# A change to a kernel

A Trainium2 kernel in raw Bass. Each change is traced through the code before it is run; then its result is given, and at the end why.

## The inputs

From the reference program:

~~~python
D_MODEL = 1024
BATCH = 1
SEQ = 512
DEPTH = 2
MEM_LEN = 256
EPS = 1e-6
ROPE_THETA = 500000.0
Q_BLOCK = 128
DIFF_HEADS = 8
DIFF_HEAD_DIM = 64
DIFF_V_DIM = 2 * DIFF_HEAD_DIM
DIFF_ROT_DIM = DIFF_HEAD_DIM // 4
DIFF_QK_WIDTH = DIFF_HEADS * 2 * DIFF_HEAD_DIM
DIFF_V_WIDTH = DIFF_HEADS * DIFF_V_DIM
DIFF_LAMBDA_STD = 0.1
MLA_HEADS = 8
MLA_Q_LORA = 512
MLA_KV_LORA = 256
MLA_NOPE_DIM = 64
MLA_ROPE_DIM = 32
MLA_V_DIM = 64
MLA_QK_DIM = MLA_NOPE_DIM + MLA_ROPE_DIM
MLA_V_WIDTH = MLA_HEADS * MLA_V_DIM
CROSS_HEADS = 4
CROSS_HEAD_DIM = 128
CROSS_WIDTH = CROSS_HEADS * CROSS_HEAD_DIM
N_BRANCHES = 3
FFN_HIDDEN = -(-8 * D_MODEL // (3 * 256)) * 256
IN_SIZES = (DIFF_QK_WIDTH, DIFF_QK_WIDTH, DIFF_V_WIDTH, MLA_Q_LORA, MLA_KV_LORA, MLA_ROPE_DIM, CROSS_WIDTH, N_BRANCHES * D_MODEL)
IN_COLS = sum(IN_SIZES)
IN_SPLIT_POINTS = tuple(sum(IN_SIZES[:j + 1]) for j in range(len(IN_SIZES) - 1))
kernel_name = "hybrid_diffattn_mla_memxattn_gated_trunk"
def setup_inputs(seed: int = 0) -> dict:
    key = jax.random.key(seed)
    ks = iter(jax.random.split(key, 32))
    def w(shape):
        return jax.random.normal(next(ks), shape, jnp.float32) * (shape[-2] ** -0.5)
    def gain(shape):
        return 1.0 + 0.02 * jax.random.normal(next(ks), shape, jnp.float32)
    x = jax.random.normal(next(ks), (BATCH, SEQ, D_MODEL), jnp.float32)
    mem = jax.random.normal(next(ks), (BATCH, MEM_LEN, D_MODEL), jnp.float32)
    offsets = jax.random.randint(next(ks), (BATCH, 1), 0, 1024, dtype=jnp.int32)
    positions = offsets + jnp.arange(SEQ, dtype=jnp.int32)[None, :]
    return {
        "x": x,
        "mem": mem,
        "positions": positions,
        "attn_norm_w": gain((DEPTH, D_MODEL)),
        "w_in": w((DEPTH, D_MODEL, IN_COLS)),
        "diff_lambda": DIFF_LAMBDA_STD * jax.random.normal(next(ks), (DEPTH, 4, DIFF_HEAD_DIM), jnp.float32),
        "diff_subln_w": gain((DEPTH, DIFF_V_DIM)),
        "w_o_diff": w((DEPTH, DIFF_V_WIDTH, D_MODEL)),
        "mla_q_norm_w": gain((DEPTH, MLA_Q_LORA)),
        "mla_w_uq": w((DEPTH, MLA_Q_LORA, MLA_HEADS * MLA_QK_DIM)),
        "mla_kv_norm_w": gain((DEPTH, MLA_KV_LORA)),
        "mla_w_ukv": w((DEPTH, MLA_KV_LORA, MLA_HEADS * (MLA_NOPE_DIM + MLA_V_DIM))),
        "w_o_mla": w((DEPTH, MLA_V_WIDTH, D_MODEL)),
        "mem_norm_w": gain((DEPTH, D_MODEL)),
        "w_mem_kv": w((DEPTH, D_MODEL, 2 * CROSS_WIDTH)),
        "w_o_cross": w((DEPTH, CROSS_WIDTH, D_MODEL)),
        "w_out": w((DEPTH, D_MODEL, D_MODEL)),
        "ffn_norm_w": gain((DEPTH, D_MODEL)),
        "w_gate_up": w((DEPTH, D_MODEL, 2 * FFN_HIDDEN)),
        "w_down": w((DEPTH, FFN_HIDDEN, D_MODEL)),
        "final_norm_w": gain((D_MODEL,)),
    }
def setup_inputs(seed=0):
    import zlib
    import numpy as np
    out = dict(_drawn_inputs(seed))
    spreads = {}
    factors = {'attn_norm_w': 2.793,
     'diff_subln_w': 4.478,
     'mla_q_norm_w': 8.0,
     'mla_kv_norm_w': 8.0,
     'mem_norm_w': 8.0,
     'ffn_norm_w': 2.901,
     'final_norm_w': 2.949}
    for name, (base, spread) in spreads.items():
        noise = np.random.default_rng([zlib.crc32(name.encode()), seed]).standard_normal(out[name].shape)
        drawn = base * np.exp(spread * noise) if base else spread * noise
        out[name] = __import__('jax').numpy.asarray(drawn.astype(out[name].dtype))
    for name, factor in factors.items():
        out[name] = (out[name] * factor).astype(out[name].dtype)
    return out
~~~

## The kernel

This version passes the check below. Parts that the changes do not touch are left out, as marked.

~~~python
import math
from contextlib import ExitStack
import numpy as np
import concourse.bass as bass
from concourse import mybir
F32 = mybir.dt.float32
F32R = mybir.dt.float32r
BF16 = mybir.dt.bfloat16
I32 = mybir.dt.int32
ACT = mybir.ActivationFunctionType
ALU = mybir.AluOpType
AX = mybir.AxisListType
P = 128
D = 1024
SEQ = 512
MEM = 256
DEPTH = 2
# ... lines 18 to 20 left out
NT = SEQ // P
NM = MEM // P
HEADS = 8
CROSS = 4
ROT_D, ROT_M = 16, 32
Q_LORA, KV_LORA = 512, 256
# ... lines 27 to 46 left out
CAUSAL = NT * (NT + 1) // 2 * P
G_ATTN, G_FFN, G_MEM, G_Q, G_KV, G_SUB, G_LAM, G_N = 0, 8, 16, 24, 28, 30, 31, 32
GAIN_COLS = DEPTH * G_N + KD
def q_off(t):
    return P * t * (t + 1) // 2
def k_off(j):
    return P * (NT * j - j * (j - 1) // 2)
class Tally:
    def __init__(self, sem, by, before=1, **stages):
        self.sem, self.by, self.start, total = sem, by, {}, 0
        for name, (per, steps) in stages.items():
            self.start[name] = (total, per)
            total += per * steps
        self.total, self.before = total, before
    def at(self, layer, stage, step=0, k=0):
        base, per = self.start[stage]
        return layer * self.total + step * per + (self.before + base + k)
    def index(self, layer, stage, step=0, k=0):
        base, per = self.start[stage]
        return layer * self.total + step * per + (base + k)
    def end(self, layers):
        return self.before + layers * self.total
def build_trunk(nc, x, mem, x_rows, positions, w_in, w_ckv, diff_lambda, w_o_diff, mla_w_uq, mla_w_ukv, w_o_mla, w_mem_kv,
                w_o_cross, w_out, w_gate_up, w_down, gain_cols, out, table_scratch, x_scratch, gate_scratch, rstd_scratch, v_scratch, c_scratch, q_latent, r_latent, k_latent):
    ctx = ExitStack()
    with ctx:
        def sem(name):
            return ctx.enter_context(nc.semaphore(name))
# ... lines 75 to 116 left out
        stat = {k: [here(f"{n}_{k}", [P, NT]) for n in ("top", "bias", "total", "inv")]
# ... lines 118 to 126 left out
        def at(name, offset, shape, dt=F32):
            return nc.alloc_sbuf_tensor_at(name, shape, dt, offset=base + offset)
# ... lines 129 to 143 left out
        T = 56 * KB
        p_a = at("p_a", T, [P, CAUSAL])
# ... lines 146 to 239 left out
        exp_done = Tally(sem("exp_done"), "act", C=(4, CROSS), B=(12, HEADS))
        prob_ready = Tally(sem("prob_ready"), "ve", C=(1, CROSS), B=(2, HEADS))
# ... lines 242 to 267 left out
        gate_stored = [Tally(sem(f"gate_stored{b}"), "act", A=(16, 1), Z=((0, 16)[b], 1), B=(16, HEADS - 1), L=((48, 32)[b], 1)) for b in range(2)]
        gate_n_stored = Tally(sem("gate_n_stored"), "act", N=(32, 1))
        gate_loaded = [Tally(sem(f"gate_loaded{b}"), "act", E=(96, 2)) for b in range(2)]
        gate_scaled = Tally(sem("gate_scaled"), "ve", E=(12, 2))
        mla_ready = Tally(sem("mla_ready"), "ve", Z=(3, 1))
        diff_ready = Tally(sem("diff_ready"), "ve", B=(2, HEADS))
        qk_hi = Tally(sem("qk_hi"), "act", B=(6, HEADS))
        qk_split = Tally(sem("qk_split"), "ve", B=(2, HEADS))
        x_stored = Tally(sem("x_stored"), "act", N1=(64, 1))
        x_loaded = Tally(sem("x_loaded"), "act", E=(16, 1))
        SSQ = dict(N1=(1, 1), A=(1, 1), B=(1, HEADS), N2=(1, 1))
        ssq_full = Tally(sem("ssq_full"), "pe", **SSQ)
        ssq_read = Tally(sem("ssq_read"), "act", **SSQ)
        rms_ready = Tally(sem("rms_ready"), "act", **SSQ)
        SQ = dict(C=(1, CROSS), F=(4, 2), H=(2, 4))
        sum_high = Tally(sem("sum_high"), "act", A=(1, 1), N2=(1, 1))
        sum_split = Tally(sem("sum_split"), "ve", A=(1, 1), N2=(1, 1))
        tile_ready = Tally(sem("tile_ready"), "ve", **SQ)
        sq_done = Tally(sem("sq_done"), "act", **SQ)
        sq_added = Tally(sem("sq_added"), "ve", 2, **SQ)
        rstd_done = Tally(sem("rstd_done"), "ve", N1=(1, 1))
        rstd_stored = Tally(sem("rstd_stored"), "act", N=(16, 1))
        rstd_loaded = Tally(sem("rstd_loaded"), "act", A=(16, 1))
        kv_done = Tally(sem("kv_done"), "pe", A=(3, 1))
        kv_squared = Tally(sem("kv_squared"), "act", A=(4, 1))
        kv_meaned = Tally(sem("kv_meaned"), "ve", A=(1, 1))
        kv_rooted = Tally(sem("kv_rooted"), "act", A=(2, 1))
        kv_ready = Tally(sem("kv_ready"), "ve", Z=(NT, 1))
        kv_flipped = Tally(sem("kv_flipped"), "pe", Z=(3, 1))
        a_squared = Tally(sem("a_squared"), "act", B=(2, HEADS))
        inv_ready = Tally(sem("inv_ready"), "ve", B=(1, HEADS))
        p_scaled = Tally(sem("p_scaled"), "act", B=(1, HEADS))
        a_added = Tally(sem("a_added"), "ve", B=(1, HEADS))
        a_high = Tally(sem("a_high"), "act", B=(1, HEADS))
        a_split = Tally(sem("a_split"), "ve", B=(1, HEADS))
        NORM = dict(A=(QT + KVT, 1), F=(4, 2), H=(2, 4))
        pair_ready = Tally(sem("pair_ready"), "ve", A=(QT, 1), F=(4, 2), H=(2, 4))
        pair_hi = Tally(sem("pair_hi"), "act", KD + 1, **NORM)
        pair_lo = Tally(sem("pair_lo"), "ve", KD + 1, **NORM)
        gl_ready = Tally(sem("gl_ready"), "ve", N1=(1, 1))
        mem_loaded = Tally(sem("mem_loaded"), "act", H=(32, 1))
        memh_hi = Tally(sem("memh_hi"), "act", N1=(KD, 1))
        memh_lo = Tally(sem("memh_lo"), "ve", N1=(KD, 1))
        outs_split_hi = Tally(sem("outs_split_hi"), "act", E=(16, 1))
        outs_split = Tally(sem("outs_split"), "ve", E=(16, 1))
        sig_ready = Tally(sem("sig_ready"), "act", E=(12, 2))
        od_used = Tally(sem("od_used"), "ve", E=(4, 2))
        om_used = Tally(sem("om_used"), "ve", E=(4, 2))
        oc_used = Tally(sem("oc_used"), "ve", E=(4, 2))
        mix_ready = Tally(sem("mix_ready"), "ve", E=(4, 2))
        mix_split_hi = Tally(sem("mix_split_hi"), "act", E=(4, 2))
        mix_split = Tally(sem("mix_split"), "ve", E=(4, 2))
        HID = dict(G=(2, FT // 2))
        gate_read = Tally(sem("gate_read"), "ve", **HID)
        silu_sig = Tally(sem("silu_sig"), "act", **HID)
        gate_used = Tally(sem("gate_used"), "ve", **HID)
        hid_ready = Tally(sem("hid_ready"), "ve", **HID)
        hid_split_hi = Tally(sem("hid_split_hi"), "act", **HID)
        hid_split = Tally(sem("hid_split"), "ve", **HID)
        const_step, const_ready = sem("const_step"), sem("const_ready")
        in_gain, in_mem, in_pos, in_lam = (sem(n) for n in ("in_gain", "in_mem", "in_pos", "in_lam"))
        in_x_row = [sem(f"in_x_row{t}") for t in range(NT)]
        in_x = [sem(f"in_x{quarter}") for quarter in range(4)]
        pre_act = sem("pre_act")
        pre_chain = sem("pre_chain")
        pre_vec, tables_stored, rope_ready = (sem(n) for n in ("pre_vec", "tables_stored", "rope_ready"))
        x_squared, x_rooted, x_root_ready, mem_squared, mem_added, mem_summed, mem_rooted, mem_sum_full, mem_rstd_done = (
            sem(n) for n in ("x_squared", "x_rooted", "x_root_ready", "mem_squared", "mem_added", "mem_summed", "mem_rooted", "mem_sum_full", "mem_rstd_done"))
# ... lines 336 to 341 stand in the diff
        tallies = [
            sq_done, sq_added, sum_high, sum_split, slot_hi, slot_done, tile_done, uq_copied, uq_split, ur_copied, ur_split, k_nope_copied, k_nope_split, q_stored, k_stored, latent_loaded, mv_high, mv_split, low_copied, om_done, score_full, bias_ready,
            exp_done, prob_ready, flip_full, flip_hi, flip_read, att_full, att_read, kv_copied,
            mla_ready, diff_ready, qk_hi, qk_split, x_stored, x_loaded, mem_loaded, xq_copied, v_copied, v_flipped, v_stored, v_loaded, v_high, v_split, xq_high, xq_split, xk_high, xk_split, c_flipped, c_stored, c_loaded, c_high, c_split, gate_copied, *gate_stored, gate_n_stored,
            *gate_loaded, gate_scaled, ssq_full, ssq_read, rms_ready, tile_ready, rstd_done, rstd_stored, rstd_loaded, kv_done,
            kv_squared, kv_meaned, kv_rooted, kv_ready, kv_flipped, a_squared, inv_ready, p_scaled, a_added, a_high, a_split, pair_ready, pair_hi, pair_lo, gl_ready, memh_hi, memh_lo,
            outs_split_hi, outs_split, sig_ready, od_used, om_used, oc_used, mix_ready,
            mix_split_hi, mix_split, gate_read, silu_sig, gate_used, hid_ready, hid_split_hi, hid_split,
            vec_step,
        ]
        def ring(stage, s, e=0):
            first, per = slot_done.start[stage]
            return (first + e * per + s) % 4
        def of_head(n, k):
            return ("Z", 0, (8, 0, 7)[k]) if n == 0 else ("B", n - 1, (0, 1, 3)[k])
        V, Q, K = range(3)
        def flip_of(h, k):
            return flip[k % 2]
        def half_of(h):
            return slice(64 * (h % 2), 64 * (h % 2) + 64)
        def rope_of(h):
            return slice(ROPE_M * (h % 4), ROPE_M * (h % 4) + ROPE_M)
        def start_counts(engine, by, started=()):
            for t in tallies:
                if t.by == by and t not in started:
                    engine.sem_inc(t.sem, 1)
        block = ctx.enter_context(nc.Block())
        @block.sync
        def _(sp):
            def load_x(quarter):
                k = slice(quarter * 2, (quarter + 1) * 2)
                sp.dma_start(xT[:, k, :], x[:, k, :]).then_inc(in_x[quarter], 16)
            def load_x_row(t):
                sp.dma_start(x_row[:, t, :], x_rows[:, t, :]).then_inc(in_x_row[t], 16)
            load_x(0)
            def slot(l, stage, step, s, *parts):
                sp.wait_ge(slot_lo.sem, slot_lo.at(l, stage, step, s - 1))
                assert len(parts) == 2
                half = ring(stage, s, step if stage == "B" else 0) % 2
                for col, src in parts:
                    sp.dma_start(raw[half][:, col:col + src.shape[1]], src).then_inc(raw_full[half], 16)
            def tiles(w, l, k0, k1, tile, width=P):
                v = w[l:l + 1, bass.ds(tile, 1), :, k0 * width:k1 * width]
                return v.rearrange("a t p c -> (a t p) c")
            def whole(w, l, tile):
                return (0, tiles(w, l, 0, 4, tile)), (4 * P, tiles(w, l, 4, 8, tile))
            def cross_slots(l, i):
                slot(l, "C", i, 0, *whole(w_in, l, i + (T_XQ + 1)))
                slot(l, "C", i, 1, *whole(w_mem_kv, l, i + 1))
                slot(l, "C", i, 2, *whole(w_mem_kv, l, i + (CROSS + 1)))
                slot(l, "C", i, 3, *whole(w_in, l, i + (T_CQ + 1)))
            def two_tiles(l, tile):
                return (0, tiles(mla_w_uq, l, 0, QT, tile)), (QT * P, tiles(mla_w_uq, l, 0, QT, tile + 1))
            def wide(l, half):
                return (0, tiles(mla_w_ukv, l, 0, 1, half, 512)), (512, tiles(mla_w_ukv, l, 1, 2, half, 512))
            def gate(l, i):
                return whole(w_in, l, T_GATE + i)
            def store_values(l, h):
                sp.wait_ge(v_flipped.sem, v_flipped.at(l, "B", h, 1))
                sp.wait_ge(v_loaded.sem, v_loaded.at(l, "B", h))
                sp.dma_start(v_scratch[h % 2, :, :], v_turned[:, :]).then_inc(v_stored.sem, 16)
            def load_values(l, h):
                sp.wait_ge(v_stored.sem, v_stored.at(l, "B", h, 16))
                sp.wait_ge(att_full.sem, att_full.at(l, "B", h - 1))
                blocks = v_scratch[h % 2, :, :].rearrange("(a j) (t b i) -> b j t a i", a=4, t=NT, b=4)
                for b in range(4):
                    rows = v_rows[h % 2][32 * b:32 * b + 32, :, :].rearrange("j t (a i) -> j t a i", a=4)
                    sp.dma_start(rows, blocks[b]).then_inc(v_loaded.sem, 16)
# ... lines 410 to 426 left out
                    sp.wait_ge(score_full.sem, score_full.at(l, "B", h - 1, 3))
# ... lines 428 to 516 left out
        def _(pool):
# ... lines 518 to 545 left out
            total = slot_lo.total * DEPTH
# ... lines 547 to 556 left out
            with pool.Fori(0, total // 4 - 1) as r:
# ... lines 558 to 561 left out
        def _(pe):
# ... lines 563 to 613 left out
                pe.wait_ge(flip_read.sem, flip_read.at(l, stage, step, k - 1) if stage == "B" or k else flip_read.at(l, stage, step, 0))
                return flip_of(step, k) if stage == "B" else flip[k % 2]
            def causal_scores(l, h, n):
                pe.wait_ge(exp_done.sem, exp_done.at(l, "B", h, 4 * n))
# ... lines 618 to 631 left out
            def causal_flip(l, h, n, part):
                p, k0 = (p_a, 0) if n == 0 else (p_b, 3)
                if part == 0:
                    pe.wait_ge(prob_ready.sem, prob_ready.at(l, "B", h, n + 1))
                fills = ((0,), (1,)) if part == 0 else ((2, 3),)
                for f, js in enumerate(fills):
                    k = k0 + 2 * part + f
                    b, col = flip_bank(l, "B", h, k), 0
                    for j in js:
                        for t in range(j, NT):
                            ins = nc.tensor.transpose(b[:, col:col + P], p[:, q_off(t) + j * P:q_off(t) + (j + 1) * P], ident[:, :])
# ... lines 643 to 645 left out
                pe.wait_ge(flip_read.sem, flip_read.at(l, "B", h, 6))
                pe.wait_ge(v_split.sem, v_split.at(l, "B", h, 1))
                pe.wait_ge(att_read.sem, att_read.at(l, "B", h, 1))
# ... lines 649 to 655 left out
                pe.wait_ge(flip_read.sem, flip_read.at(l, "B", h, 3))
                pe.wait_ge(att_read.sem, att_read.at(l, "B", h))
# ... lines 658 to 676 left out
            def latent_keys(l, banks):
                width = KV_LORA + ROPE_M
                pe.wait_ge(exp_done.sem, exp_done.at(l, "B", 0))
                pe.wait_ge(flip_read.sem, flip_read.at(l, "B", 0))
# ... lines 681 to 709 left out
                pe.wait_ge(a_split.sem, a_split.at(l, "B", h, 1))
                mm(proj[1][:, :], ones_r[:, :], sq_hi[:, :], start=True, stop=True).then_inc(ssq_full.sem, 1)
            def latent_scores(l, h):
                pe.wait_ge(latent_loaded.sem, latent_loaded.at(l, "B", h, 48))
# ... lines 714 to 721 left out
                    pe.wait_ge(diff_ready.sem, diff_ready.at(l, "B", h, 2))
                    head_squares(l, h - 1)
                pe.wait_ge(qk_split.sem, qk_split.at(l, "B", h, 2))
# ... lines 725 to 730 left out
                unit(l, "B", h, 2, 0, (v_copied, v_copied.at(l, "B", n, 1)), KD, h_rhs, w=w(2)).then_inc(slot_done.sem, 1)
                latent_attend(l, h)
                unit(l, "B", h, 3, 1, (diff_ready, diff_ready.at(l, "B", n, 1)), KD, h_rhs, w=w(3)).then_inc(slot_done.sem, 1)
# ... lines 734 to 736 left out
                unit(l, "B", h, 4, 0, None, 4, lambda k: h_rhs(k + 4), first=4 * P, start=False, w=w(4)).then_inc(slot_done.sem, 1)
                latent_scores(l, n)
                causal_attend(l, h)
            def last_head(l, h):
# ... lines 741 to 743 left out
                pe.wait_ge(diff_ready.sem, diff_ready.at(l, "B", h, 2))
                head_squares(l, h - 1)
                pe.wait_ge(qk_split.sem, qk_split.at(l, "B", h, 2))
# ... lines 747 to 759 left out
                pe.wait_ge(exp_done.sem, exp_done.at(l, "B", h + 1))
# ... lines 761 to 776 left out
            def cross_scores(l, i):
                pe.wait_ge(kv_copied.sem, kv_copied.at(l, "C", i, 1))
                pe.wait_ge(xq_copied.sem, xq_copied.at(l, "C", i, 1))
                pe.wait_ge(exp_done.sem, exp_done.at(l, "C", i))
# ... lines 781 to 795 left out
            def cross_flip(l, i):
                pe.wait_ge(prob_ready.sem, prob_ready.at(l, "C", i, 1))
                for j in range(NM):
                    b = flip_bank(l, "C", i, j)
                    for t in range(NT):
                        ins = nc.tensor.transpose(b[:, t * P:(t + 1) * P], p_a[:, t * MEM + j * P:t * MEM + (j + 1) * P], ident[:, :])
# ... lines 802 to 920 left out
                query_tiles(l, 3, (proj[1], att), ((diff_ready, diff_ready.at(l, "B", 0, 1)), (mla_ready, mla_ready.at(l, "Z", 0, 2))))
# ... lines 922 to 926 left out
                pe.wait_ge(ssq_read.sem, ssq_read.at(l, "B", 0))
# ... lines 928 to 955 left out
                                pe.wait_ge(ssq_read.sem, ssq_read.at(l, "B", HEADS))
# ... lines 957 to 1041 left out
        def _(act):
            sc = nc.scalar
# ... lines 1044 to 1047 left out
            def copy(out, in_):
                return sc.activation(out, in_, ACT.Copy)
# ... lines 1050 to 1068 left out
            def exps(l, stage, step, n, k, p, scale, first=0, last=NT):
                _, bias, total, _ = stat[k]
                act.wait_ge(bias_ready.sem, bias_ready.at(l, stage, step, n + 1))
                for t in range(first, last):
                    if stage == "C":
                        src, dst = score[t // 2][:, (t % 2) * MEM:(t % 2 + 1) * MEM], p[:, t * MEM:(t + 1) * MEM]
                    else:
                        src = score[{3: 0, 1: 1, 2: 2}[t]][:, 0:(t + 1) * P] if t else first_sum[:, :]
                        dst = p[:, q_off(t):q_off(t) + (t + 1) * P]
                    sc.activation(dst, src, ACT.Exp, bias=bias[:, t:t + 1], scale=scale,
                                  accum_out=total[:, t:t + 1]).then_inc(exp_done.sem, 1)
# ... lines 1080 to 1085 left out
                    act.wait_ge(att_full.sem, att_full.at(l, "B", h, n))
# ... lines 1087 to 1089 left out
                    act.wait_ge(flip_full.sem, flip_full.at(l, "B", h, k + 3))
# ... lines 1091 to 1095 left out
                act.wait_ge(att_full.sem, att_full.at(l, "B", h))
                act.wait_ge(v_loaded.sem, v_loaded.at(l, "B", h, 64))
                copy(v_hi[:, 0:NT - 1, :], v_rows[h % 2][:, 0:NT - 1, :]).then_inc(v_high.sem, 1)
            def query_nope(l, k, s, n, b):
                if n == 0:
                    act.wait_ge(tile_done.sem, tile_done.at(l, "Z", 0, s))
                else:
                    act.wait_ge(slot_done.sem, slot_done.at(l, "Z", 0, s + 1))
                copy(q_parts[k][:, 0, :], b[:, :]).then_inc(uq_copied.sem, 1)
            def key_nope(l, k, b):
                if k < 3:
                    act.wait_ge(tile_done.sem, tile_done.at(l, "Z", 0, k + 4))
                else:
                    act.wait_ge(slot_done.sem, slot_done.at(l, "Z", 0, 6))
                copy(k_parts[k][:, 0, :], b[:, :]).then_inc(k_nope_copied.sem, 1)
            def latent_value_high(l, t, b):
                if t < 3:
                    act.wait_ge(tile_done.sem, tile_done.at(l, "Z", 0, t + 7))
                else:
                    act.wait_ge(slot_done.sem, slot_done.at(l, "Z", 0, 7))
                copy(mv[:, :, t, 0:V_M], b[:, :].rearrange("p (h d) -> p h d", h=HEADS)).then_inc(mv_high.sem, 1)
            def query_turned(l, r):
                act.wait_ge(mla_ready.sem, mla_ready.at(l, "Z", 0, r + 1))
                copy(r_parts[r][:, 0, :], r_whole[r][:, :]).then_inc(ur_copied.sem, 1)
            def squares(l, stage, step, k, src):
                act.wait_ge(tile_ready.sem, tile_ready.at(l, stage, step, k + 1))
                act.wait_ge(sq_added.sem, sq_added.at(l, stage, step, k))
                scale = (Q_LORA if stage == "C" else D) ** -0.5
                sc.activation(square[:, :], src, ACT.Square, scale=scale).then_inc(sq_done.sem, 1)
            def rms(l, stage, step, k, sums=ssq, r=rstd):
                act.wait_ge(ssq_full.sem, ssq_full.at(l, stage, step, k + 1))
                sc.activation(r[:, :], sums[:, :], ACT.Ln, bias=eps[:, 0:1]).then_inc(ssq_read.sem, 1)
                act.wait_ge(ssq_read.sem, ssq_read.at(l, stage, step, k + 1))
                sc.activation(r[:, :], r[:, :], ACT.Exp, scale=-0.5).then_inc(rms_ready.sem, 1)
            def sum_hi_copy(added, dst, src):
                act.wait_ge(sq_added.sem, added)
                copy(dst[:, :], src[:, :]).then_inc(sum_high.sem, 1)
            def pair_high(l, stage, k, dst, step=0):
                act.wait_ge(pair_ready.sem, pair_ready.at(l, stage, step, k + 1))
                copy(dst, pair[:, k % 2, :]).then_inc(pair_hi.sem, 1)
            def query_high(l, h):
                act.wait_ge(diff_ready.sem, diff_ready.at(l, "B", h, 1))
                copy(q1[0:64, :], mid[0:64, :]).then_inc(qk_hi.sem, 1)
                copy(q2[64:P, :], mid[64:P, :]).then_inc(qk_hi.sem, 1)
            def key_high(l, h):
                act.wait_ge(diff_ready.sem, diff_ready.at(l, "B", h, 2))
                copy(k1[0:64, :], mid[0:64, :]).then_inc(qk_hi.sem, 1)
                copy(k2[64:P, :], mid[64:P, :]).then_inc(qk_hi.sem, 1)
                copy(k1[64:P, :], mid[0:64, :]).then_inc(qk_hi.sem, 1)
                copy(k2[0:64, :], mid[64:P, :]).then_inc(qk_hi.sem, 1)
            def outs_high(l, k):
                copy(outs_hi[:, k, :], outs[:, k, :]).then_inc(outs_split_hi.sem, 1)
            def att_mla(l, h):
                act.wait_ge(att_full.sem, att_full.at(l, "B", h, 1))
                copy(att_low[0:V_M, :], att[V_M:2 * V_M, :]).then_inc(low_copied.sem, 1)
            def att_square(l, h):
                act.wait_ge(att_full.sem, att_full.at(l, "B", h, 2))
                act.wait_ge(ssq_full.sem, ssq_full.at(l, "B", h))
                act.wait_ge(att_read.sem, att_read.at(l, "B", h, 1))
                sc.activation(a_sq[0:64, :], att[0:64, :], ACT.Square, scale=float(P) ** -0.5).then_inc(a_squared.sem, 1)
                sc.activation(sq_up[0:64, :], att[64:P, :], ACT.Square, scale=float(P) ** -0.5).then_inc(a_squared.sem, 1)
            def scale_first(l, h):
                act.wait_ge(inv_ready.sem, inv_ready.at(l, "B", h, 1))
                for t in range(NT):
                    s = p_b[:, q_off(t):q_off(t) + (t + 1) * P]
                    ins = sc.activation(s, s, ACT.Copy, scale=stat["d1"][3][:, t:t + 1])
                ins.then_inc(p_scaled.sem, 1)
            def att_sum_high(l, h):
                act.wait_ge(a_added.sem, a_added.at(l, "B", h, 1))
                copy(sq_hi[0:64, :], a_sq[0:64, :]).then_inc(a_high.sem, 1)
# ... lines 1166 to 1171 stand in the diff
                causal_high(l, h, 0, 0)
                act.wait_ge(flip_full.sem, flip_full.at(l, "B", h))
                exps(l, "B", h, 1, "d1", p_b, DIFF_SCALE)
                split_ahead(l, "B", h, 1, h)
                causal_high(l, h, 0, 1)
                scale_first(l, h)
                if h:
                    act.wait_ge(att_read.sem, att_read.at(l, "B", h))
                    outs_high(l, h - 1)
                act.wait_ge(flip_full.sem, flip_full.at(l, "B", h, 3))
                exps(l, "B", h, 2, "d2", p_a, DIFF_SCALE)
                split_ahead(l, "B", h, 2, h)
                query_high(l, n)
                copy_gate(l, "B", h, 2, 0, 0)
                split_ahead(l, "B", h, 3, h)
                att_mla(l, h)
                store_gate(l, "B", h, 0, h * 2 + GATES_B)
                values_high(l, h)
                causal_high(l, h, 1, 0)
                split_ahead(l, "B", h, 4, h)
                causal_high(l, h, 1, 1)
                key_high(l, n)
                copy_gate(l, "B", h, 4, 0, 1)
                att_square(l, h)
                store_gate(l, "B", h, 1, h * 2 + (GATES_B + 1))
                exps(l, "B", n, 0, "m", p_a, MLA_SCALE, last=2)
                att_sum_high(l, h)
            def last_head(l, h):
                exps(l, "B", h, 0, "m", p_a, MLA_SCALE, first=2)
                split_ahead(l, "L", 0, 0)
                rms(l, "B", h - 1, 0, proj[1])
                copy_gate(l, "L", 0, 0, 0, 0)
                causal_high(l, h, 0, 0)
                store_gate(l, "L", 0, 0, GATES_L)
                act.wait_ge(flip_full.sem, flip_full.at(l, "B", h))
                exps(l, "B", h, 1, "d1", p_b, DIFF_SCALE)
                split_ahead(l, "L", 0, 1)
                copy_gate(l, "L", 0, 1, 1, 1)
                causal_high(l, h, 0, 1)
                split_ahead(l, "L", 0, 2)
                scale_first(l, h)
                act.wait_ge(flip_full.sem, flip_full.at(l, "B", h, 3))
                exps(l, "B", h, 2, "d2", p_a, DIFF_SCALE)
                store_gate(l, "L", 0, 1, GATES_L + 1)
                copy_gate(l, "L", 0, 2, 0, 2)
                split_ahead(l, "L", 0, 3)
                att_mla(l, h)
                values_high(l, h)
                for k in SPLIT[6:9]:
                    outs_high(l, k)
                for b in range(2):
                    act.wait_ge(gate_stored[b].sem, gate_stored[b].at(l, "L"))
                act.wait_ge(gate_n_stored.sem, gate_n_stored.at(l, "N", 0, 32))
                act.wait_ge(q_stored.sem, q_stored.at(l, "Z", 0, 96))
                for e in range(2):
                    load_gates(l, 0, e)
                store_gate(l, "L", 0, 2, GATES_L + 2)
                causal_high(l, h, 1, 0)
                copy_gate(l, "L", 0, 3, 1, 3)
                split_ahead(l, "L", 0, 4)
                act.wait_ge(att_read.sem, att_read.at(l, "B", h))
                for k in SPLIT[9:11]:
                    outs_high(l, k)
                store_gate(l, "L", 0, 3, GATES_L + 3)
                causal_high(l, h, 1, 1)
                outs_high(l, SPLIT[11])
                act.wait_ge(att_read.sem, att_read.at(l, "B", h, 1))
# ... lines 1239 to 1247 left out
            def cross_step(l, i):
                exps(l, "C", i, 0, "m", p_a, CROSS_SCALE)
# ... lines 1250 to 1281 left out
            def first_tile(k):
                act.wait_ge(in_x[k // 2], 16)
                sc.activation(h_hi[:, k, :], xT[:, k, :], ACT.Copy, scale=gains[:, k:k + 1]).then_inc(pair_hi.sem, 1)
            def memory_tiles(l):
                if l == 0:
                    act.wait_ge(in_mem, 16)
                for k in range(KD):
                    c = l * G_N + G_MEM + k
                    sc.activation(mem_hi[:, k, :], memT[:, k, :], ACT.Copy, scale=gains[:, c:c + 1]).then_inc(memh_hi.sem, 1)
            sc.preload_act_table_set(LN_EXP)
# ... lines 1292 to 1307 left out
            def root(sums, r, squared, n, done):
                act.wait_ge(squared, n)
                sc.activation(r[:, :], sums[:, :], ACT.Ln, bias=eps[:, 0:1]).then_inc(squared, 1)
                act.wait_ge(squared, n + 1)
                sc.activation(r[:, :], r[:, :], ACT.Exp, scale=-0.5).then_inc(done, 1)
            def row_squares(rows, landed, sums, squared, t0, t1):
                for t in range(t0, t1):
                    act.wait_ge(landed[t], 16)
                    sc.activation(rows[:, t, :], rows[:, t, :], ACT.Square, scale=float(D) ** -0.5, accum_out=sums[:, t:t + 1]).then_inc(squared, 1)
            def memory_squares(k0, k1):
                for k in range(k0, k1):
                    sc.activation(mem_square[:, k, :], memT[:, k, :], ACT.Square, scale=float(D) ** -0.5).then_inc(mem_squared, 1)
# ... lines 1320 to 1361 left out
            def early_cross(l):
                split_ahead(l, "N", 0, 5)
                if l == 0:
                    act.wait_ge(pre_vec, 1)
                    sc.activation(lam_exp[:, :], lam_sum[:, :], ACT.Exp).then_inc(pre_act, 1)
            def sines():
                act.wait_ge(pre_vec, 2)
                for kind, (sin, cos) in enumerate(((sin_d, cos_d), (sin_m[:, :], cos_m[:, :]))):
                    sc.activation(sin, ang[:, kind, :], ACT.Sin)
                    ins = sc.activation(cos, ang[:, kind, :], ACT.Sin, scale=0.5)
                ins.then_inc(pre_act, 1)
                sc.preload_act_table_set(LN_EXP)
# ... lines 1374 to 1392 left out
            for l in range(DEPTH):
# ... lines 1394 to 1425 left out
                for t, b in enumerate(kv_bank):
# ... lines 1427 to 1430 left out
                    sc.activation(kv_square[:, t, :], b[:, 0:KV_LORA], ACT.Square, scale=float(KV_LORA) ** -0.5,
                                  accum_out=kv_mean[:, t:t + 1]).then_inc(kv_squared.sem, 1)
                act.wait_ge(kv_meaned.sem, kv_meaned.at(l, "A", 0, 1))
                sc.activation(kv_scale[:, :], kv_mean[:, :], ACT.Ln, bias=eps[:, 0:1]).then_inc(kv_rooted.sem, 1)
                act.wait_ge(kv_rooted.sem, kv_rooted.at(l, "A", 0, 1))
                sc.activation(kv_scale[:, :], kv_scale[:, :], ACT.Exp, scale=-0.5).then_inc(kv_rooted.sem, 1)
# ... lines 1437 to 1440 left out
                for k in range(KVT):
                    act.wait_ge(kv_flipped.sem, kv_flipped.at(l, "Z", 0, k + 1))
                    sc.activation(ckv_hi[:, k, :], score[1 + k][:, :], ACT.Copy, scale=gl[:, G_KV + k:G_KV + k + 1]).then_inc(pair_hi.sem, 1)
# ... lines 1444 to 1465 left out
                sc.activation(warm[:, :], eps[:, :], ACT.Sigmoid)
                for b in range(2):
                    act.wait_ge(gate_stored[b].sem, gate_stored[b].at(l, "L", 0, (48, 32)[b]))
                act.wait_ge(att_read.sem, att_read.at(l, "B", HEADS))
                act.dma_start(xT[:, :, :], (x_scratch if l else x)[:, :, :]).then_inc(x_loaded.sem, 16)
                outs_high(l, 7)
                for jj in range(2):
                    for e in range(4):
                        for g in range(3):
                            act.wait_ge(gate_scaled.sem, gate_scaled.at(l, "E", jj, 3 * e + g + 1))
                            one = 3 * (e % 2) + (1, 2, 0)[g]
                            sc.activation(gate_in[:, one, :], gate_in[:, one, :], ACT.Sigmoid).then_inc(sig_ready.sem, 1)
# ... lines 1478 to 1487 left out
                sc.preload_act_table_set(LN_EXP)
# ... lines 1489 to 1498 left out
                sc.activation(warm[:, :], eps[:, :], ACT.Sigmoid)
                def gate_up(t):
                    for e in range(2):
# ... lines 1502 to 1505 left out
                        sc.activation(sig_f[:, e, :], gate_n[:, :], ACT.Sigmoid).then_inc(silu_sig.sem, 1)
# ... lines 1507 to 1513 left out
                sc.preload_act_table_set(LN_EXP if l < DEPTH - 1 else SQRT)
# ... lines 1515 to 1540 left out
            for half in range(2):
                cols, pair_t, t = slice(half * HALF, (half + 1) * HALF), slice(2 * half, 2 * half + 2), 2 * half + 1
                act.wait_ge(half_added, half + 1)
                sc.activation(square[:, cols], xT[:, KD - 1, cols], ACT.Square, scale=float(D) ** -0.5).then_inc(half_squared, 1)
                act.wait_ge(ssq_full.sem, ssq_full.end(DEPTH) + half + 1)
                sc.activation(rstd[:, pair_t], ssq[:, pair_t], ACT.Sqrt, bias=eps[:, 0:1]).then_inc(rms_ready.sem, 1)
                act.wait_ge(y_rstd, half + 1)
                for part, (c0, c1) in enumerate(((0, D // 2), (D // 2, (KD - 1) * P))):
                    sc.activation(y_out[:, t, c0:c1], y_out[:, t, c0:c1], ACT.Copy, scale=rstd[:, t:t + 1]).then_inc(y_scaled[1], 1)
# ... lines 1550 to 1555 left out
        def _(ve):
# ... lines 1557 to 1559 left out
            state = {"origin": 0, "n": 0}
            def begin(l, stage, step=0):
                state["origin"], state["n"] = vec_step.at(l, stage, step), 0
            def end(stage):
                assert state["n"] == vec_step.start[stage][1], (stage, state["n"])
            def chain(ins):
                state["n"] += 1
                ins.then_inc(vec_step.sem, 1)
                ve.wait_ge(vec_step.sem, state["origin"] + state["n"])
# ... lines 1569 to 1572 left out
            def rope(dst, src, rows, cos, sin, mask, last):
                ve.wait_ge(last[0].sem, last[1])
                v.tensor_tensor(mid[rows, :], src[rows, :], cos[rows, :], ALU.mult)
                chain(v.stream_shuffle(rot[rows, :], src[rows, :], mask))
                chain(v.tensor_tensor(rot[rows, :], rot[rows, :], sin[rows, :], ALU.mult))
# ... lines 1578 to 1580 left out
                    ve.wait_ge(qk_hi.sem, qk_hi.at(l, "B", h, k + 1))
# ... lines 1582 to 1587 left out
                    ve.wait_ge(qk_hi.sem, qk_hi.at(l, "B", h, 3 if n == 0 else 6))
                    ins = v.tensor_tensor(k_lo[rows, :], mid[rows, :], k[rows, :].bitcast(F32), ALU.subtract)
                ins.then_inc(qk_split.sem, 1)
            def maxima(l, stage, step, n, k, scale):
                top, bias, _, _ = stat[k]
                if stage == "B":
# ... lines 1594 to 1599 left out
                    chain(ins)
                    chain(v.tensor_tensor(first_sum[:, :], score[1][:, 2 * P:3 * P], first_low[:, :], ALU.add))
# ... lines 1602 to 1609 left out
                chain(ins)
                v.tensor_scalar(bias[:, :], top[:, :], -scale, None, ALU.mult).then_inc(bias_ready.sem, 1)
            def invert(l, stage, step, n, k):
                _, _, total, inv = stat[k]
                ve.wait_ge(exp_done.sem, exp_done.at(l, stage, step, 4 * (n + 1)))
                chain(v.reciprocal(inv[:, :], total[:, :]))
            def invert_first(l, h):
                ve.wait_ge(exp_done.sem, exp_done.at(l, "B", h, 8))
                v.reciprocal(stat["d1"][3][:, :], stat["d1"][2][:, :]).then_inc(inv_ready.sem, 1)
            def normalise(p, inv, off, size):
                for t in range(NT):
                    s = p[:, off(t):off(t) + size(t)]
                    ins = v.tensor_scalar(s, s, inv[:, t:t + 1], None, ALU.mult)
                return ins
# ... lines 1624 to 1635 left out
                ve.wait_ge(v_high.sem, v_high.at(l, "B", h, 1))
                v.tensor_tensor(v_lo[:, 0:NT - 1, :], v_rows[h % 2][:, 0:NT - 1, :], v_hi[:, 0:NT - 1, :].bitcast(F32), ALU.subtract).then_inc(v_split.sem, 1)
            def turn_values(l, h):
                ve.wait_ge(v_copied.sem, v_copied.at(l, "B", h, 1))
                ve.wait_ge(v_stored.sem, v_stored.at(l, "B", h))
                v.transpose(v_turned[:, :], vT[:, :]).then_inc(v_flipped.sem, 1)
            def query_rope(l, r, b):
# ... lines 1643 to 1649 left out
                chain(v.stream_shuffle(rot[:, :], b[:, :], SHUF_M))
                chain(v.tensor_tensor(rot[:, :], rot[:, :], sin_m[:, :], ALU.mult))
# ... lines 1652 to 1660 left out
                ve.wait_ge(ur_copied.sem, ur_copied.at(l, "Z", 0, r + 1))
                v.tensor_tensor(r_parts[r][:, 1, :], r_whole[r][:, :], r_parts[r][:, 0, :].bitcast(F32), ALU.subtract).then_inc(ur_split.sem, 1)
            def key_nope_low(l, t, b):
                ve.wait_ge(k_nope_copied.sem, k_nope_copied.at(l, "Z", 0, t + 1))
                v.tensor_tensor(k_parts[t][:, 1, :], b[:, :], k_parts[t][:, 0, :].bitcast(F32), ALU.subtract).then_inc(k_nope_split.sem, 1)
            def key_turned(l):
                rows = slice(NOPE, NOPE + ROPE_M)
                ve.wait_ge(kv_flipped.sem, kv_flipped.at(l, "Z", 0, 3))
                ve.wait_ge(mla_ready.sem, mla_ready.at(l, "Z", 0, 2))
                chain(rope(k_turned, score[0], rows, cos_m, sin_m, SHUF_M, (qk_split, qk_split.at(l, "B", 0, 1))))
                chain(v.tensor_copy(mk[rows, 0, :], k_turned[rows, :]))
                v.tensor_tensor(mk[rows, 1, :], k_turned[rows, :], mk[rows, 0, :].bitcast(F32), ALU.subtract).then_inc(mla_ready.sem, 1)
            def att_mla(l, h):
                ve.wait_ge(low_copied.sem, low_copied.at(l, "B", h, 1))
                v.tensor_tensor(outs[half_of(h), 8 + h // 2, :], att[0:V_M, :], att_low[0:V_M, :], ALU.add).then_inc(att_read.sem, 1)
            def out_qk(l, h, which, b, last=None):
                stage, step, s = of_head(h, which)
                ve.wait_ge(slot_done.sem, slot_done.at(l, stage, step, s + 1))
                last = last or (qk_split, qk_split.at(l, "B", h, 1 if which == K else 0))
                rope(mid, b, slice(0, P), cos_d, sin_d, SHUF_D, last).then_inc(diff_ready.sem, 1)
            def rms(l, stage, k):
                ve.wait_ge(rms_ready.sem, rms_ready.at(l, stage, 0, k + 1))
            def newton(r, c0=0, n=SEQ, work=square, sums=ssq, step=chain):
                w, r, s = work[:, 0:n], r[:, c0:c0 + n], sums[:, c0:c0 + n]
                step(v.tensor_tensor(w, r, r, ALU.mult))
                step(v.scalar_tensor_tensor(w, s, EPS, w, ALU.add, ALU.mult))
                step(v.tensor_scalar(w, w, -0.5, 1.5, ALU.mult, ALU.add))
                return v.tensor_tensor(r, r, w, ALU.mult)
            def norm(l, stage, k0, src, gain, n, hi, lo):
                def low(k):
                    ve.wait_ge(pair_hi.sem, pair_hi.at(l, stage, 0, k0 + k + 1))
                    v.tensor_tensor(lo[:, k, :], pair[:, (k0 + k) % 2, :], hi[:, k, :].bitcast(F32), ALU.subtract).then_inc(pair_lo.sem, 1)
                for k in range(n):
                    if k >= 2:
                        ve.wait_ge(pair_lo.sem, pair_lo.at(l, stage, 0, k0 + k - 1))
                    v.scalar_tensor_tensor(pair[:, (k0 + k) % 2, :], src[:, k, :], gl[:, gain + k:gain + k + 1], rstd[:, :],
                                           ALU.mult, ALU.mult).then_inc(pair_ready.sem, 1)
                    if k:
                        low(k - 1)
                low(n - 1)
            def add_square(l, stage, step, k, acc):
                ve.wait_ge(sq_done.sem, sq_done.at(l, stage, step, k + 1))
                v.tensor_tensor(acc[:, :], acc[:, :], square[:, :], ALU.add).then_inc(sq_added.sem, 1)
                ve.wait_ge(sq_added.sem, sq_added.at(l, stage, step, k + 1))
            def sum_lo_rest(high, dst, src, hi):
                ve.wait_ge(sum_high.sem, high)
                v.tensor_tensor(dst[:, :], src[:, :], hi[:, :].bitcast(F32), ALU.subtract).then_inc(sum_split.sem, 1)
            def outs_low(l, k):
                ve.wait_ge(outs_split_hi.sem, outs_split_hi.at(l, "E", 0, SPLIT.index(k) + 1))
                v.tensor_tensor(outs_lo[:, k, :], outs[:, k, :], outs_hi[:, k, :].bitcast(F32), ALU.subtract).then_inc(outs_split.sem, 1)
            def both_maps(l, h):
                invert(l, "B", h, 2, "d2")
                chain(v.tensor_scalar(lam_scale[:, :], stat["d2"][3][:, :], gl[:, G_LAM:G_LAM + 1], None, ALU.mult))
                ve.wait_ge(p_scaled.sem, p_scaled.at(l, "B", h, 1))
                for t in range(NT):
                    s = slice(q_off(t), q_off(t) + (t + 1) * P)
                    ins = v.scalar_tensor_tensor(p_b[:, s], p_a[:, s], lam_scale[:, t:t + 1], p_b[:, s], ALU.mult, ALU.add)
                ins.then_inc(prob_ready.sem, 1)
            def square_add(l, h):
                ve.wait_ge(a_squared.sem, a_squared.at(l, "B", h, 2))
                v.tensor_tensor(a_sq[0:64, :], a_sq[0:64, :], sq_up[0:64, :], ALU.add).then_inc(a_added.sem, 1)
            def square_low(l, h):
                ve.wait_ge(a_high.sem, a_high.at(l, "B", h, 1))
                v.tensor_tensor(sq_hi[64:P, :], a_sq[0:64, :], sq_hi[0:64, :].bitcast(F32), ALU.subtract).then_inc(a_split.sem, 1)
            def out_diff(l, h):
                ve.wait_ge(rms_ready.sem, rms_ready.at(l, "B", h, 1))
                v.scalar_tensor_tensor(one(outs, h), att[:, :], gl[:, G_SUB:G_SUB + 1], rstd[:, :], ALU.mult, ALU.mult).then_inc(att_read.sem, 1)
# ... lines 1728 to 1735 stand in the diff
                    out_diff(l, h - 1)
                causal_low(l, h, 0, 0)
                invert_first(l, h)
                turn_values(l, n)
                causal_low(l, h, 0, 1)
                maxima(l, "B", h, 2, "d2", DIFF_SCALE)
                out_qk(l, n, Q, proj[1])
                both_maps(l, h)
                query_low(l, n)
                att_mla(l, h)
                values_low(l, h)
                if h:
                    outs_low(l, h - 1)
                causal_low(l, h, 1, 0)
                out_qk(l, n, K, proj[1])
                causal_low(l, h, 1, 1)
                key_low(l, n, lambda: maxima(l, "B", n, 0, "m", MLA_SCALE))
                square_add(l, h)
                square_low(l, h)
                end("B")
            def last_head(l, h):
                begin(l, "L")
                invert(l, "B", h, 0, "m")
                normalise(p_a, stat["m"][3], q_off, lambda t: (t + 1) * P).then_inc(prob_ready.sem, 1)
                maxima(l, "B", h, 1, "d1", DIFF_SCALE)
                out_diff(l, h - 1)
                causal_low(l, h, 0, 0)
                causal_low(l, h, 0, 1)
                invert_first(l, h)
                maxima(l, "B", h, 2, "d2", DIFF_SCALE)
                both_maps(l, h)
                att_mla(l, h)
                values_low(l, h)
                for k in SPLIT[6:9]:
                    outs_low(l, k)
                causal_low(l, h, 1, 0)
                for k in SPLIT[9:11]:
                    outs_low(l, k)
                causal_low(l, h, 1, 1)
                for k in SPLIT[11:14]:
                    outs_low(l, k)
                square_add(l, h)
                outs_low(l, SPLIT[14])
                square_low(l, h)
                scale_gates(l, 0, 0)
                out_diff(l, h)
                outs_low(l, SPLIT[15])
                end("L")
            def scale_gates(l, jj, e):
                b = e % 2
                ve.wait_ge(gate_loaded[b].sem, gate_loaded[b].at(l, "E", jj, 48 * (e // 2 + 1)))
                for g in (1, 2, 0):
                    t = gate_in[:, 3 * b + g, :]
                    v.tensor_tensor(t, t, rstd_x[:, :], ALU.mult).then_inc(gate_scaled.sem, 1)
            def cross_prob(l, i):
                maxima(l, "C", i, 0, "m", CROSS_SCALE)
                add_square(l, "C", i, 0, q_sum)
                if i == 0:
                    first_memory_low(l)
                    if l == 0:
                        lambda_sums()
                invert(l, "C", i, 0, "m")
                normalise(p_a, stat["m"][3], lambda t: t * MEM, lambda t: MEM).then_inc(prob_ready.sem, 1)
            def cross_low(l, i):
                for j in range(NM):
                    s = slice(j * SEQ, (j + 1) * SEQ)
                    flip_low(l, "C", i, j, pt_lo[:, s], flip[j][:, :], pt_hi[:, s])
            def first_memory_low(l):
# ... lines 1804 to 1908 left out
            def new_layer(l):
# ... lines 1910 to 1930 left out
                chain(v.memset(q_sum[:, :], 0.0))
# ... lines 1932 to 1950 left out
            for l in range(DEPTH):
# ... lines 1952 to 1986 left out
                chain(v.tensor_tensor(rstd_n2[:, :], rstd_n[:, :], rstd_n[:, :], ALU.mult))
# ... lines 1988 to 1996 left out
                chain(v.tensor_tensor(sin_d, sin_d, rstd_x[:, :], ALU.mult))
                ve.wait_ge(kv_rooted.sem, kv_rooted.at(l, "A", 0, 2))
                chain(v.tensor_tensor(kv_scale[:, :], kv_scale[:, :], rstd_n[:, :], ALU.mult))
# ... lines 2000 to 2033 left out
                for jj in range(2):
                    begin(l, "E", jj)
                    for e in range(4):
# ... lines 2037 to 2047 left out
                        chain(v.tensor_tensor(mix[:, :], mix[:, :], gates[2], ALU.add))
# ... lines 2049 to 2065 left out
                chain(newton(rstd))
                v.memset(x_sum[:, :], 0.0)
                end("N2")
                def gate_up(t):
                    begin(l, "G", t)
                    for e in range(2):
# ... lines 2072 to 2078 left out
                        chain(v.tensor_tensor(gated[:, :], gated[:, :], rstd[:, :], ALU.mult))
# ... lines 2080 to 2103 left out
            state["origin"], state["n"] = vec_step.end(DEPTH), 0
            gain = DEPTH * G_N + KD - 1
            for half in range(2):
# ... lines 2107 to 2116 left out
                v.reciprocal(rstd[:, t:t + 2], rstd[:, t:t + 2]).then_inc(y_rstd, 1)
# ... lines 2118 to 2176 left out
        args.append(nc.dram_tensor(name, (tiles, P, 2, SEQ), F32, kind="Internal").ap())
# ... lines 2178 to 2180 left out
~~~

## The check

Each version is built for the chip and then run in the instruction-level simulator with its race detector on. The run must end, and the outputs must be finite and agree with the reference within bounds. A version can fail by a data race, a semaphore race, a deadlock, NaN or inf, wrong values, a read of memory that it has not written, or a refusal by the build. The simulator fills memory that was never written with NaN and refuses most reads of bytes that still belong to an earlier tile. The race detector takes semaphore waits and drains, with what follows from them, as order. Queue order serves between TensorE's matmuls and transposes, except in the row-tile case below; on another engine it does not order a compute instruction's write after an earlier compute instruction's read, whatever the distance. It also counts as data races, when nothing orders them, two engines on one PSUM bank and 32-partition quadrant, reads included; two matmuls from different row tiles of one tiling mode into one bank and quadrant; and two Pool instructions in which different Q7 cores both read or both write the same 16 partitions, the cores being counted from each operand's start partition. A wait on an engine's compute instruction covers its earlier compute instructions. Most reads of SBUF or PSUM bytes last written under another tensor's name are refused, padding included.

## Change 1, to the kernel above

~~~diff
--- before.py
+++ after.py
@@ -336,6 +336,7 @@
         n_sum_high, n_sum_split = sem("n_sum_high"), sem("n_sum_split")
         half_done, half_added, half_squared = (sem(n) for n in ("half_done", "half_added", "half_squared"))
         y_ready, y_flipped, y_copied, y_rstd, stored = (sem(n) for n in ("y_ready", "y_flipped", "y_copied", "y_rstd", "stored"))
+        first_inverted, first_scaled = sem("first_inverted"), sem("first_scaled")
         y_scaled = [sem("y_scaled0"), sem("y_scaled1")]
         vec_step = Tally(sem("vec_step"), "ve", N1=(4, 1), C=(2, CROSS), A=(1, 1), P=(17, 1), B=(16, HEADS - 1), L=(9, 1),
                          E=(4, 2), N2=(4, 1), G=(2, FT // 2))
@@ -1166,6 +1167,12 @@
             def head(l, h):
                 n = h + 1
                 exps(l, "B", h, 0, "m", p_a, MLA_SCALE, first=2 if h else 0)
+                if h == 0:
+                    act.wait_ge(first_inverted, l + 1)
+                    for t in range(2):
+                        s = p_a[:, q_off(t):q_off(t) + (t + 1) * P]
+                        ins = sc.activation(s, s, ACT.Copy, scale=stat["m"][3][:, t:t + 1])
+                    ins.then_inc(first_scaled, 1)
                 split_ahead(l, "B", h, 0, h)
                 if h:
                     rms(l, "B", h - 1, 0, proj[1])
@@ -1728,8 +1735,20 @@
             def head(l, h):
                 n = h + 1
                 begin(l, "B", h)
-                invert(l, "B", h, 0, "m")
-                normalise(p_a, stat["m"][3], q_off, lambda t: (t + 1) * P).then_inc(prob_ready.sem, 1)
+                if h:
+                    invert(l, "B", h, 0, "m")
+                    normalise(p_a, stat["m"][3], q_off, lambda t: (t + 1) * P).then_inc(prob_ready.sem, 1)
+                else:
+                    _, _, total, inv = stat["m"]
+                    ve.wait_ge(exp_done.sem, exp_done.at(l, "B", 0, 4))
+                    v.reciprocal(inv[:, :], total[:, :]).then_inc(first_inverted, 1)
+                    ve.wait_ge(first_inverted, l + 1)
+                    s = p_a[:, q_off(3):q_off(3) + SEQ]
+                    v.tensor_scalar(s, s, inv[:, 3:4], None, ALU.mult)
+                    ve.wait_ge(first_scaled, l + 1)
+                    s = p_a[:, q_off(2):q_off(2) + 3 * P]
+                    v.tensor_scalar(s, s, inv[:, 2:3], None, ALU.mult).then_inc(prob_ready.sem, 1)
+                    state["n"] += 1
                 out_v(l, n, 0)
                 maxima(l, "B", h, 1, "d1", DIFF_SCALE)
                 if h:
~~~

### Trace

1. The hunks, in order.
   - Hunk 1 adds two semaphores, `first_inverted` and `first_scaled`. They are plain semaphores, not entries of `tallies`.
   - Hunk 2, ScalarE `head`: for `h == 0`, after `exps(... "m", p_a ...)`, there is a wait on `first_inverted`, then an in-place `ACT.Copy` scaling of `p_a` row tiles t=0 and t=1 by `stat["m"][3]`, the last of which increments `first_scaled`.
   - Hunk 3, VectorE `head`: for `h` nonzero the old two lines stay. For `h == 0` the reciprocal increments `first_inverted`, tile 3 is scaled, `first_scaled` is waited on, tile 2 is scaled and increments `prob_ready`, and `state["n"] += 1` follows. It touches `p_a`, `stat["m"]`, `prob_ready`, and the host-side count behind `vec_step`.

2. The column ranges of `p_a`. `q_off(t) = P*t*(t+1)//2` gives 0, 128, 384, 768 for t = 0..3.
   - ScalarE takes `q_off(0):+128` = 0:128 and `q_off(1):+256` = 128:384.
   - VectorE takes `q_off(3):+SEQ` = 768:1280 and `q_off(2):+3*P` = 384:768.
   - CAUSAL = 4*5/2*128 = 1280. The four ranges tile the buffer exactly and none overlap. Do the two engines collide in `p_a`? They do not: 0:384 against 384:1280.

3. Is each scale operand written before it is read?
   - The reciprocal reads `total` after `ve.wait_ge(exp_done.sem, exp_done.at(l, "B", 0, 4))`, the same value that `invert` used with n=0, namely `4 * (n + 1)` = 4.
   - For h=0 the ScalarE call uses `first=0` and `last=NT`, so four Exp instructions give the four increments.
   - The reciprocal's completion raises `first_inverted`. ScalarE waits for `l + 1`, and VectorE waits for `l + 1` before tile 3. The Trainium skill warns, on the VectorE page, that a per-partition scalar read straight after its writer on the same engine is stale without a semaphore. That semaphore is `ve.wait_ge(first_inverted, l + 1)`. This closes.

4. ScalarE's reads of `p_a` come after its own Exp writes. `first_inverted` rises only after VectorE saw all four `exp_done` increments, so the ScalarE wait also orders the scaling after the Exps. The operands are SBUF with a `[P, 1]` scale, the same form as `scale_first`, and `scale * in` with Copy gives the product. Legality closes on ScalarE, which takes `[128,1]` pointer scales.

5. The new semaphores by value. Nothing but the added lines touches them in the printed code.
   - `first_inverted`: layer 0 raises it 0 to 1, and both waiters ask for 1. Layer 1 raises it 1 to 2, and both ask for 2.
   - `first_scaled`: the t=1 Copy raises it 0 to 1 in layer 0 and 1 to 2 in layer 1. VectorE asks for `l + 1`.
   - Is there a cycle between the two engines? ScalarE waits for the reciprocal, which waits for ScalarE's earlier Exps. VectorE then waits for the ScalarE scaling, which comes straight after those Exps in ScalarE's queue. No cycle lies inside this handshake.

6. `prob_ready` for head 0. `prob_ready` has B=(2, HEADS). Before the change `normalise(...).then_inc(prob_ready.sem, 1)` gave the first of the two. Now the tile-2 `tensor_scalar` gives it, after `first_scaled`. TensorE waits in `causal_flip` for `prob_ready.at(l, "B", h, n + 1)`. That increment covers tile 3 as the earlier VectorE instruction and covers ScalarE's tiles through the wait. The count is still one, and the readers are ordered.

7. `vec_step` in head 0. `invert` ended with `chain(v.reciprocal(inv[:, :], total[:, :]))`. `chain` does three things: `state["n"] += 1`, `ins.then_inc(vec_step.sem, 1)`, and `ve.wait_ge(vec_step.sem, state["origin"] + state["n"])`. The new branch calls neither `invert` nor `chain`. It sends the reciprocal's increment to `first_inverted`, and then executes `state["n"] += 1`, a Python count made while the kernel is traced. The question is whether anything in the branch raises `vec_step.sem`. The instructions and their targets are: reciprocal, `first_inverted`; tile-3 scaling, none; tile-2 scaling, `prob_ready`. None of them raises `vec_step`.

8. The numbers for layer 0. `vec_step` has N1=(4,1), C=(2,CROSS), A=(1,1), P=(17,1), B=(16, HEADS-1).
   - The base of B is 4 + 8 + 1 + 17 = 30, and `before` is 1, raised by `start_counts` because `vec_step` is in `tallies` with `by` "ve".
   - `begin(l, "B", 0)` sets origin to 31 and n to 0. The semaphore stands at 31 when all earlier chained steps are done.
   - Before the change the reciprocal raised it to 32 and waited for 32.
   - Now n becomes 1 with the semaphore still at 31. The next `chain` sets n = 2, raises the semaphore to 32 on completion, and waits for origin + 2 = 33.

9. Is there a next `chain` in head 0? `maxima(l, "B", h, 1, "d1", DIFF_SCALE)` contains, for stage "B", `chain(ins)` and then `chain(v.tensor_tensor(first_sum[:, :], ...))`. `out_v` is left out; should it chain, the stall would only come earlier. So VectorE meets a wait for 33 with the semaphore at 32 within head 0.

10. Could another increment supply the missing one? Every later raise of `vec_step` by the printed code comes from a `chain` that stands behind this wait in VectorE's own queue. `start_counts` raises it once at the start, which `before=1` already counts. The preceding stages cannot hold a spare one where they are printed: for C, `cross_prob` chains once in `maxima` and once in `invert`, equal to the 2 per step. `end` also asserts the exact chained count of a stage. Could an omitted line raise `vec_step` apart from `chain`? A permanent surplus of one would weaken every later `chain` wait of the earlier kernel, and no printed line shows such a raise.

11. Does the build stop it first? `end("B")` asserts `state["n"] == 16`. With the manual `+= 1` in place of the lost chained step, the sum stays 16, so the assertion holds. The shortage is in the semaphore alone, which the assertion does not see.

12. The rest of the machine after the stall. VectorE is held, so the `"d1"` `bias_ready` for head 0 never rises. ScalarE then stops in `exps(l, "B", h, 1, "d1", p_b, DIFF_SCALE)` at `act.wait_ge(bias_ready.sem, ...)`, and TensorE stops behind the held VectorE. No engine can raise `vec_step` again.

13. Weighing. The data movement is sound: disjoint `p_a` ranges, an ordered reciprocal, and exact counts on both new semaphores. The certain fault is the substitution of `state["n"] += 1` for a chained instruction. It leaves `vec_step` one short on every schedule, and the first `chain` wait after it in head 0 of layer 0 cannot be met. No race or wrong value comes before it in the printed lines. The forecast is a hang.

Verdict before the run: it deadlocks (chance of passing: 3 in 100).

### Result

The version deadlocked.

~~~text
DeadlockException: Deadlock detected!
simulate(): machine quiescent with 46 timeline(s) still parked — deadlock:
  core 0 I-10434: parked on SemWait { wait: SyncWait { sync_type: semaphore, id: 120, ant_name: Some("bias_ready"), wait_mode: sem_ge_imm, wait_value: Some(7), wait_reg: None }, receive_overhead_ns: 8 }
  core 0 I-13683: parked on SemWait { wait: SyncWait { sync_type: semaphore, id: 245, ant_name: Some("vec_step"), wait_mode: sem_ge_imm, wait_value: Some(33), wait_reg: None }, receive_overhead_ns: 7 }
[cut]
~~~

## Trying a fix

Steps 7 to 10 found it: `vec_step` parks VectorE at 33 with 32 reachable, and `bias_ready` 7 is step 12's ScalarE wait. The message is cut. The repair must supply one real raise; tile 3's scaling is free, the reciprocal's increment being taken. Only this branch has the slip.

~~~diff
--- before.py
+++ after.py
@@ -1745,9 +1745,8 @@
                     ve.wait_ge(first_inverted, l + 1)
                     s = p_a[:, q_off(3):q_off(3) + SEQ]
-                    v.tensor_scalar(s, s, inv[:, 3:4], None, ALU.mult)
+                    chain(v.tensor_scalar(s, s, inv[:, 3:4], None, ALU.mult))
                     ve.wait_ge(first_scaled, l + 1)
                     s = p_a[:, q_off(2):q_off(2) + 3 * P]
                     v.tensor_scalar(s, s, inv[:, 2:3], None, ALU.mult).then_inc(prob_ready.sem, 1)
-                    state["n"] += 1
                 out_v(l, n, 0)
                 maxima(l, "B", h, 1, "d1", DIFF_SCALE)
~~~

The chained scaling of tile 3 raises `vec_step` from 31 to 32 and waits for 32, so the next chained step reaches 33 and the assertion in `end` still counts 16. The added wait depends only on VectorE's own work, so it brings no cycle. ScalarE's share stays ordered by both new semaphores. The remaining risk is a fault in a left-out line that the hang hid, which looks small. Chance of passing: 92 in 100.

The patched version passed the check.

The run confirms that the shortage was the fault of the failing version; the patched version was not run on a chip. The patch cures it: a real instruction now backs the count. Chaining the reciprocal and letting ScalarE wait on `vec_step` should also serve, but it was not tried. That `bias_ready` 7 is ScalarE's wait rests partly on a left-out line, the one that declares `bias_ready`.

## Why change 1 failed

The deciding rule comes from the code: `chain` waits for origin plus count, so each count needs one increment of `vec_step.sem`. Before the change, `chain(v.reciprocal(...))` inside `invert` supplied both together. A chip would hang too (not run): the Trainium skill's page on debugging hangs names unsatisfiable semaphore waits as a usual cause.

The trace in hindsight. Steps 7 and 8 decided it, and they hold.

Step 10 is false where it says "`end` also asserts the exact chained count of a stage". `end` asserts `state["n"]`, which the bare line raises: 16 is counted in head 0 while 15 instructions raise the semaphore. Step 11 puts this right.

Step 10's view that earlier stages hold no spare rests on left-out lines, among them `first_memory_low` and `lambda_sums`; the deadlock settles that doubt for this run. In step 12 the TensorE stop is in no printed line of the message. The wait for 33 stands behind both new handshakes in VectorE's queue, so the failing run got past them in layer 0; the patched version passes with them kept in both layers.

To carry over. When a change takes an instruction out of a helper such as `chain` and adjusts its build-time counter by hand, recount the semaphore's real increments against the next wait. An assertion on the counter does not see the shortage.
